# A change to a kernel

A Trainium2 kernel in raw Bass. Each change is traced through the code before it is run; then its result is given, and at the end why.

## The inputs

From the reference program:

~~~python
D_MODEL = 1024
BATCH = 1
SEQ = 256
DEPTH = 2
F32 = jnp.float32
RMS_EPS = 1e-6
NEG = -1e30
N_ATTN_HEADS = 8
ATTN_HEAD_DIM = 64
ATTN_WIDTH = N_ATTN_HEADS * ATTN_HEAD_DIM
REL_BUCKETS = 32
REL_MAX_DIST = 1024
SSD_HEADS = 24
SSD_HEAD_DIM = 64
SSD_INNER = SSD_HEADS * SSD_HEAD_DIM
SSD_GROUPS = 4
SSD_STATE = 128
SSD_CONV = 4
SSD_CHUNK = 128
SSD_XBC = SSD_INNER + 2 * SSD_GROUPS * SSD_STATE
SWA_KV_HEADS = 2
SWA_WINDOW = 128
SWA_BLOCK = 128
GDN_HEADS = 12
GDN_HEAD_DIM = 128
GDN_INNER = GDN_HEADS * GDN_HEAD_DIM
GDN_CONV = 4
GDN_CHUNK = 64
MOBA_BLOCK = 256
MOBA_TOPK = 3
MOBA_QBLOCK = 128
FFN_DIM = 2816
FFN_CONV = 3
MIX_WIDTH = SSD_INNER + ATTN_WIDTH
AB_SIZES = (SSD_INNER, SSD_XBC, SSD_HEADS, ATTN_WIDTH, SWA_KV_HEADS * ATTN_HEAD_DIM, SWA_KV_HEADS * ATTN_HEAD_DIM)
AB_COLS = sum(AB_SIZES)
AB_SPLITS = tuple(int(v) for v in np.cumsum(AB_SIZES)[:-1])
CD_COLS = sum(CD_SIZES)
CD_SPLITS = tuple(int(v) for v in np.cumsum(CD_SIZES)[:-1])
~~~

The reference program's inputs, by name, type and shape:

~~~text
x: float32 [1, 256, 1024]
c: float32 [1, 1024]
rel_bias: float32 [32, 8]
norm_w: float32 [2, 4, 1024]
ada_w: float32 [2, 1024, 6144]
ada_b: float32 [2, 6144]
ab_w_in: float32 [1, 1024, 4888]
ab_w_out: float32 [1, 2048, 1024]
ssd_conv_w: float32 [1, 4, 2560]
ssd_conv_b: float32 [1, 2560]
ssd_dt_bias: float32 [1, 24]
ssd_a_log: float32 [1, 24]
ssd_d: float32 [1, 24]
ssd_norm_w: float32 [1, 1536]
swa_sinks: float32 [1, 8]
cd_w_in: float32 [1, 1024, 7704]
cd_w_out: float32 [1, 2048, 1024]
gdn_conv_w: float32 [1, 4, 4608]
gdn_dt_bias: float32 [1, 12]
gdn_a_log: float32 [1, 12]
gdn_norm_w: float32 [1, 128]
ffn_w_up: float32 [2, 1024, 5632]
ffn_conv_w: float32 [2, 3, 5632]
ffn_conv_b: float32 [2, 5632]
ffn_w_down: float32 [2, 2816, 1024]
~~~

## The kernel

This version passes the check below. Parts that the changes do not touch are left out, as marked.

~~~python
from contextlib import ExitStack
import numpy as np
import concourse.bass as bass
from concourse import mybir
F32 = mybir.dt.float32
F32R = mybir.dt.float32r
ACT = mybir.ActivationFunctionType
ALU = mybir.AluOpType
AX = mybir.AxisListType
ds = bass.ds
P = 128
D_MODEL, SEQ = 1024, 256
DT = D_MODEL // P
NB = SEQ // P
AH, AD = 8, 64
SSD_H, SSD_P, SSD_G = 24, 64, 4
HPG = SSD_H // SSD_G
GH, GD, GC = 12, 128, 64
FT = 2816 // P
NEG = -1e30
EPS_COL = 1e-6
XBC_T, ZT, GQ_T, MIX_T = 20, 12, 36, 16
def layout():
    parts, n = {}, 0
    for name, count in (("dt0", 1), ("conv0", XBC_T), ("q0", 4), ("k0", 1), ("v0", 1), ("z0", ZT), ("out0", MIX_T),
                        ("up0", 2 * FT), ("down0", FT), ("dt1", 1), ("conv1", GQ_T), ("q1", 4), ("k1", 4), ("v1", 4),
                        ("z1", ZT), ("out1", MIX_T), ("up1", 2 * FT), ("down1", FT)):
        parts[name] = (n, count)
        n += count
# ... lines 30 to 34 left out
ADA_GROUPS = [range(m, m + 4) for m in range(52, 72, 4)] + [range(m, m + 2) for m in range(72, ADA_UNITS, 2)]
# ... lines 36 to 39 left out
for _name, _rows in (("c", 8), ("ada_b", 96), ("norm", 64), ("conv0_w", 80), ("conv0_b", 20), ("ssd_norm", 12),
                     ("conv1_w", 144), ("gdn_norm", 1), ("up_w", 264), ("up_b", 88)):
    PRM[_name] = PRM_COLS
    PRM_COLS += _rows
PRM_G = -(-PRM_COLS // P)
ROW = {"dt_bias0": 0, "a_log0": 24, "d": 48, "sinks": 72, "dt_bias1": 80, "a_log1": 92}
# ... lines 46 to 56 stand in the diff
    put = lambda name, v: c.__setitem__((slice(None), slice(CST[name], CST[name] + v.shape[1])), v)
    put("ident", np.eye(P))
    put("ident_wrap", np.eye(P)[:, :64])
    put("ones", np.ones((P, P)))
    put("triu", p <= f)
    put("triu_chunk", (p <= f) & (p // GC == f // GC))
    put("same_chunk", p // GC == f // GC)
    put("keep", np.where(f >= p, -NEG, NEG))
    s, t = p % GC, np.arange(GC)[None, :]
    put("keep_chunk", np.where(t >= s, -NEG, NEG))
    for lv in range(LEVELS):
        b = 1 << lv
        m = (s // (2 * b) == t // (2 * b)) & (s // b % 2 == 0) & (t // b % 2 == 1)
# ... lines 70 to 76 stand in the diff
    r = np.zeros((33, 2, 384), np.float32)
    for v in range(2):
        for i in range(384):
            dist = 255 - i
# ... lines 81 to 85 left out
def build(nc, w_dram, ada_dram, x_dram, prm_dram, row_dram, cst_dram, bucket_dram, rel_dram, scratch, out_dram):
    with ExitStack() as ctx:
        sem = lambda name: ctx.enter_context(nc.semaphore(name))
        cursor = [-(-nc.sbuf_base // 32) * 32]
        def sb(name, shape, dt=F32, at=None):
            size = int(np.prod(shape[1:])) * 4
# ... lines 92 to 100 left out
        KB = 1024
# ... lines 102 to 107 left out
        cst = sb("cst", [P, CST_COLS])
        prm = sb("prm", [P, PRM_G * P])
        rows = sb("rows", [P, ROW_COLS])
# ... lines 111 to 120 left out
        ada_first = sb("ada_first", [P, 4, 8, P], at=arena + 62 * KB)
        ada_mid = sb("ada_mid", [P, 4, 8, P], at=arena + 20 * KB)
        ada_ssd = sb("ada_ssd", [P, 4, 8, P], at=at_hi)
# ... lines 124 to 143 left out
        bucket = sb("bucket", [P, 2, 384], at=arena + 24 * KB)
        rel = sb("rel", [P, 8], at=arena + 20 * KB + PRM_G * 512)
        bias_vec = sb("bias_vec", [P, 2, 384], at=arena + 27 * KB)
        dt_rows = sb("dt_rows", [P, SEQ], at=arena + 60 * KB)
        v_rows = sb("v_rows", [P, SEQ], at=arena + 61 * KB)
        scores = sb("scores", [P, AH, 384], at=at_hi)
# ... lines 150 to 153 left out
        biases = (sb("bias0", [P, AH, SEQ], at=arena + 48 * KB), sb("bias1", [P, AH, SEQ], at=at_hi + 14 * KB))
# ... lines 155 to 186 left out
        PB = [ctx.enter_context(nc.psum_tensor(f"proj{i}", [P, 512], F32)) for i in range(4)]
        AB = [ctx.enter_context(nc.psum_tensor(f"acc{i}", [P, 512], F32)) for i in range(4)]
        BANKS = PB + AB
        ada_ps = AB[3]
        def C(name, a=0, n=None, p0=0, p1=P):
            n = n or 128
            return cst[p0:p1, CST[name] + a:CST[name] + a + n]
        EPS = cst[:, CST["eps"]:CST["eps"] + 1]
# ... lines 195 to 201 stand in the diff
        w_rounded, w_split, w_used = sem("w_rounded"), sem("w_split"), sem("w_used")
        ada_rows_mm, ada_copied = sem("ada_rows_mm"), sem("ada_copied")
        ada_terms, ada_added, mods_read = sem("ada_terms"), sem("ada_added"), sem("mods_read")
        act_step, dve_step = sem("act_step"), sem("dve_step")
        rel_ones, prm_turned, prm_ready, c_ready = (sem(n) for n in ("rel_ones", "prm_turned", "prm_ready", "c_ready"))
        vec_mm, vec_copied = sem("vec_mm"), sem("vec_copied")
        gain_made, g_spread, g_copied = (sem(n) for n in ("gain_made", "g_spread", "g_copied"))
        y_first, y_sqd, y_part, y_root, y_scaled, x_ready = (
            sem(n) for n in ("y_first", "y_sqd", "y_part", "y_root", "y_scaled", "x_ready"))
        x_sq, x_part, x_root, x_diag, x_turned, h_plain, h_scaled, h_rounded, h_ready = (
            sem(n) for n in ("x_sq", "x_part", "x_root", "x_diag", "x_turned", "h_plain", "h_scaled", "h_rounded", "h_ready"))
        z_silu = sem("z_silu")
        dt_read, conv_first, conv_taps, conv_done = (sem(n) for n in ("dt_read", "conv_first", "conv_taps", "conv_done"))
        copied = sem("copied")
        dt_copied, dt_turned, v0_copied, v0_turned = (sem(n) for n in ("dt_copied", "dt_turned", "v0_copied", "v0_turned"))
        up_first, up_taps, gelu_done, prod_done, g_rounded, g_ready = (
            sem(n) for n in ("up_first", "up_taps", "gelu_done", "prod_done", "g_rounded", "g_ready"))
        s_scored, s_biased, s_max, s_exp, s_norm = (sem(n) for n in ("s_scored", "s_biased", "s_max", "s_exp", "s_norm"))
        s_turned, s_copied, s_out, s_rounded, s_ready = (
            sem(n) for n in ("s_turned", "s_copied", "s_out", "s_rounded", "s_ready"))
        gate_abs, gate_exp, gate_ln, gate_ready = (sem(n) for n in ("gate_abs", "gate_exp", "gate_ln", "gate_ready"))
        d_item_mm, d_item, d_cum_mm, d_cum, d_tail, d_xd = (sem(n) for n in ("ssd_item_mm", "ssd_item", "ssd_cum_mm", "ssd_cum", "ssd_tail", "ssd_xd"))
        d_stepped = sem("ssd_stepped")
        d_decay_mm, d_diff, d_decay, d_mmat, d_y_mm, d_y = (
            sem(n) for n in ("ssd_decay_mm", "ssd_diff", "ssd_decay", "ssd_mmat", "ssd_y_mm", "ssd_y"))
        d_gated, d_sq, d_sum, d_root, d_inv, d_spread, d_mix, d_rounded, mix_ready = (
            sem(n) for n in ("ssd_gated", "ssd_sq", "ssd_sum", "ssd_root", "ssd_inv", "ssd_spread", "ssd_mix", "ssd_rounded", "mix_ready"))
        q_sqd, q_summed, q_read, k_sqd, k_root, k_scaled = (
            sem(n) for n in ("q_sqd", "q_summed", "q_read", "k_sqd", "k_root", "k_scaled"))
        v_turned, v_copied, k_turned, k_copied = (sem(n) for n in ("v_turned", "v_copied", "k_turned", "k_copied"))
        g_cum_mm, g_cum, g_tail, g_tot = (sem(n) for n in ("gdn_cum_mm", "gdn_cum", "gdn_tail", "gdn_total"))
        g_decay_mm, g_diff, g_decay, g_gram_mm, g_gram = (
            sem(n) for n in ("gdn_decay_mm", "gdn_diff", "gdn_decay", "gdn_gram_mm", "gdn_gram"))
        i_off, i_y_mm, i_y, i_z_mm, i_zt_mm, i_inv = (
            sem(n) for n in ("inv_off", "inv_y_mm", "inv_y", "inv_z_mm", "inv_zt_mm", "inv_done"))
        g_scaled = sem("gdn_scaled")
        c_ks_mm, c_resid, c_tr_mm, c_vnew, c_o_mm, c_o, c_u_mm, c_state = (
            sem(n) for n in ("scan_ks_mm", "scan_resid", "scan_tr_mm", "scan_vnew", "scan_o_mm", "scan_o", "scan_u_mm", "scan_state"))
        o_ms = sem("o_ms")
        zeroed, resid_zeroed = sem("zeroed"), sem("resid_zeroed")
        o_sqd, o_root, o_scaled, o_turned, o_mixed, o_rounded = (
            sem(n) for n in ("o_sqd", "o_root", "o_scaled", "o_turned", "o_mixed", "o_rounded"))
        o_split = sem("o_split")
# ... lines 245 to 260 left out
        before = {n: max((m for m in freed if m < n and bank_id(m) == bank_id(n)), default=None) for n in freed}
# ... lines 262 to 270 left out
                    for j in range(4, 4 + span):
                        step(4 * i + j, i, j)
            for k in range(min(4, cnt) + span * groups, cnt):
                step(k, 0, k)
        def w_half(n, a):
# ... lines 276 to 281 stand in the diff
            return ring[:, m % size:m % size + count], size
        quad_rows = lambda i: (PB[2 - i % 2] if i < 4 else PB[3] if i > 6 else PB[2] if i == 5 else AB[3])[:, P * (i % 2 + 1):P * (i % 2 + 2)]
        ada_buffer = lambda p: (ada_pairs if 72 <= ADA_GROUPS[p][0] < 92 else ada_sum)[:, p % 2]
        ada_group = lambda m: next(p for p, q in enumerate(ADA_GROUPS) if m in q)
        names = {}
        def S(name, a=0, n=48, p0=0, p1=P):
# ... lines 288 to 292 left out
        def bc(ap, *shape):
            return ap.broadcast_to(list(shape))
# ... lines 295 to 299 left out
        O_BANK = (AB[3], PB[2])
        Y_BANK = (AB[2], AB[3], PB[2])
        POSTS = ("out0", "down0", "out1", "down1")
        G_BANKS = ((PB[0], PB[1]), (PB[1], PB[3]), (PB[0], PB[3]), (PB[1], PB[3]))
        G_ROWS = (g_low, g_low, g_high, g_low)
        ADA_BANK = {"down0": PB[0], "q1": PB[3], "k1": PB[3],
                    "v1": PB[3], "out1": PB[1], "down1": PB[2]}
# ... lines 307 to 313 left out
        def k_tail(name, k):
            if name == "out1":
                return not 2 <= k < 14
            count = {"down0": 20}.get(name, 4)
            return k >= count if isinstance(k, int) else count <= 4
        V_BANK = (PB[0], PB[1])
        OUT_STEPS = [(g, b) for g in range(GH // 4) for b in range(NB)]
        GRAM_BANK = (AB[0], AB[1], AB[3], PB[3], PB[0], PB[3])
        SCAN_O = (PB[1], AB[0], AB[1])
# ... lines 323 to 326 left out
        def _(sp):
            def load_w(n, i=0):
                if n >= 4:
                    sp.wait_ge(w_split, 8 * i + 2 * n - 6)
                sp.dma_start(raw[:, n % 4].rearrange("p (o a) b -> p o (a b)", o=1),
                             w_dram[:, ds(4 * i + n, 1), :]).then_inc(w_landed[n % 4], 16)
            def load_ada(m):
# ... lines 334 to 345 stand in the diff
                        for j in range(4):
                            load_w(n0 + j, i)
                for n in range(n0 + (end - n0) // 4 * 4, end):
                    load_w(n)
            def hankel_load(v):
# ... lines 351 to 372 stand in the diff
            stream(4, n_q0 + 2)
            for k in range(4):
                load_w(n_q0 + 2 + k)
                load_ada(16 + k)
            load_w(n_z0)
            load_w(n_z0 + 1)
            for k in range(4):
                for m in range(20 + 4 * k, 24 + 4 * k):
                    load_ada(m)
                load_w(n_z0 + 2 + k)
            stream(n_z0 + 6, n_z0 + 8)
            sp.wait_ge(s_ready, 4)
            for k in range(4):
                for m in range(36 + 4 * k, 40 + 4 * k):
                    load_ada(m)
# ... lines 388 to 390 left out
            for m in range(52, 60):
                load_ada(m)
            stream(n_up0 + 4, n_down0 + 4)
            for k in range(12):
                load_w(n_down0 + 4 + k)
                if k >= 4:
                    load_ada(56 + k)
            for k in range(8, 12):
                load_w(n_down0 + 8 + k)
                load_ada(60 + k)
            stream(n_down0 + 20, n_q1 - 20)
            sp.wait_ge(x_ready, 6)
            hankel_load(1)
            for m in range(72, 76):
                stream(n_q1 - 20 + 4 * (m - 72), n_q1 - 16 + 4 * (m - 72))
                load_ada(m)
            stream(n_q1 - 4, n_q1 + 4)
            stream(n_q1 + 4, n_q1 + 7)
            for m in (76, 77):
                load_ada(m)
            load_w(n_q1 + 7)
            for m in (78, 79):
                load_ada(m)
            stream(n_q1 + 8, n_out1 + 6)
            sp.wait_ge(c_o, 12)
            for m in range(80, 86):
                load_ada(m)
            stream(n_out1 + 6, n_out1 + 9)
            for k in (0, 2, 4):
                load_ada(86 + k)
                load_ada(87 + k)
# ... lines 422 to 424 left out
            sp.wait_ge(ada_added, 92)
            for m in range(92, 96):
                load_ada(m)
            stream(n_up1 + 4, UNITS)
            for q, (b, c) in enumerate(((0, slice(0, D_MODEL)), (1, slice(0, 512)), (1, slice(512, D_MODEL)))):
                sp.wait_ge(x_ready, 10 + q)
                sp.dma_start(out_dram[:, b, c], x[:, b, c]).then_inc(out_stored, 16)
            sp.wait_ge(out_stored, 48)
        @block.tensor
        def _(pe):
# ... lines 435 to 445 stand in the diff
                last.then_inc(ada_rows_mm, 1)
            def ada_turn(i):
                pe.wait_ge(ada_copied, i + 1)
                mm(PB[3][:, 4 * i:4 * i + 4], ada_rows[:, i % 2], cst[:, CST["ident"]:CST["ident"] + P:32]).then_inc(ada_added, 4)
            def ada_sums(m, bank):
                p = ada_group(m)
                pe.wait_ge(ada_terms, 8 * p + 8)
                for q in range(len(ADA_GROUPS[p])):
                    last = mm(bank[:, m + q:m + q + 1], ada_buffer(p)[:, q], C("ones", 0, 1))
# ... lines 455 to 459 left out
            def project_first(n, norm):
# ... lines 461 to 463 left out
                for t in range(8):
                    a, q = t // 4, t % 4
                    hi, lo, _ = w_half(n, a)
                    if norm and t in (0, 2):
                        turn_x(norm, 1, (2 + t // 2,))
# ... lines 469 to 477 left out
            def turn_dt(layer):
                bank = banks[PARTS[f"dt{layer}"][0]]
                pe.wait_ge(dt_copied, layer + 1)
                for b in range(NB):
                    last = mm(bank[:, SEQ + 24 * b:SEQ + 24 * b + 24], dt_rows[:, b * P:b * P + P], C("ident", 0, 24))
# ... lines 483 to 525 left out
            def accumulate(post, some):
                name = POSTS[post]
                n0, cnt = PARTS[name]
                for k in some:
# ... lines 530 to 532 left out
                    elif k >= 4:
# ... lines 534 to 548 left out
            def spread_gain(post):
                layer, which = post // 2, 2 * (post % 2) + 1
                pe.wait_ge(gain_made, 4 * layer + which + 1)
                for k in range(DT):
                    last = mm(G_BANKS[post][k // 4][:, (k % 4) * P:(k % 4) * P + P], bc(gain[:, layer, which, k:k + 1], P, P), C("ident"))
                last.then_inc(g_spread, 1)
            def turn_x(norm, b, banks_):
                pe.wait_ge(x_diag, 2 * norm + b + 1)
                for m in banks_:
                    for k in (2 * m, 2 * m + 1):
                        last = mm(acc(k)[:, b * P:b * P + P], x[:, b, k * P:k * P + P], diag[:, b])
                    if b:
                        last.then_inc(x_turned, 1)
            def column_sums(out, tile, col, start, stop):
                for b in range(NB):
                    last = mm(out[:, 0:P], tile[:, b * P:b * P + P], C("pick", P - 1 - col - b), start and b == 0, stop)
                return last
            def spread_rows(out, cols):
                for b in range(NB):
                    last = mm(out[:, b * P:b * P + P], bc(cols[:, b:b + 1], P, P), C("ident"))
                return last
            def keep_busy(post, name, count):
# ... lines 571 to 574 left out
                for _ in range(count):
                    mm(banks[n][:, :], C("ident"), cst[:, 0:512])
            def attention(layer):
                n8 = AH * layer
# ... lines 579 to 582 left out
                for h in range(AH):
# ... lines 584 to 587 left out
                    mm(AB[h % 3][:, 0:SEQ], q_[:, 0:P], k_[:, 0:SEQ])
                    mm(AB[h % 3][:, SEQ:SEQ + P], q_[:, P:2 * P], k_[:, 0:P]).then_inc(s_scored, 1)
                    if layer == 0 and h == 2:
                        pe.wait_ge(v0_copied, 1)
                        for b in range(NB):
                            last = pe.transpose(banks[PARTS["v0"][0]][:, SEQ + b * P:SEQ + b * P + P], v_rows[:, b * P:b * P + P], C("ident"))
# ... lines 594 to 657 left out
            def ssd():
# ... lines 659 to 680 left out
                mm(PB[2][:, 48:72], C("ones"), S("da", 0, 24)).then_inc(d_cum_mm, 1)
# ... lines 682 to 730 left out
            def stacks(out, a, b, m):
                for q in range(8):
                    for j in range(2):
                        r = row_half(j)
                        last = mm(out[r, q * GC:q * GC + GC], a[r, 8 * m + q], b[r, 8 * m + q] if b is not None else C("ident_chunk", 0, GC, r.start, r.stop))
                return last
            def query_lengths(n):
                pe.wait_ge(q_sqd, n + 1)
                for e in range(2):
                    for b in range(NB):
                        col = 96 + b * GH + 2 * n + e
                        for j in range(2):
                            t = slice(b * P + (1 - j) * GC, b * P + (2 - j) * GC)
                            last = mm(PB[3][row_half(j), col:col + 1], q_sq[:, n % 3, e, t], C("ones", 0, 1))
                last.then_inc(q_summed, 1)
            def turn_keys(n):
# ... lines 747 to 750 left out
                for q in range(4):
                    b, h = (4 * n + q) // GH, (4 * n + q) % GH
                    last = pe.transpose(AB[n % 4][:, q * P:q * P + P], conv1[:, 12 + h, b * P:b * P + P], C("ident"))
                last.then_inc(k_turned, 1)
            def turn_values(n):
# ... lines 756 to 760 left out
                for q in range(4):
                    b, h = (4 * n + q) // GH, (4 * n + q) % GH
                    last = pe.transpose(AB[(n + 2) % 4][:, q * P:q * P + P], conv1[:, 24 + h, b * P:b * P + P], C("ident"))
                last.then_inc(v_turned, 1)
            def decay_sums():
                pe.wait_ge(gate_ready, 2)
                either = [bc(C("same_chunk", j * GC, 1), P, P) for j in range(2)]
                for q, summed in enumerate([C("triu_chunk"), C("same_chunk")] + either):
                    last = mm(PB[2][:, 24 * q:24 * q + 24], summed, S("da", 0, 24))
                last.then_inc(g_cum_mm, 1)
            def decays(n):
# ... lines 772 to 775 left out
                for q in range(4):
                    last = mm(AB[n % 4][:, q * P:q * P + P], bc(S("da", 4 * n + q, 1), P, P), C("triu_chunk"))
# ... lines 778 to 787 left out
            def gdn():
# ... lines 789 to 865 left out
                for n, (g, b) in enumerate(OUT_STEPS):
# ... lines 867 to 871 left out
                    for q in range(4):
                        last = mm(PB[1 + n % 3][:, q * P:q * P + P], o_tok[:, b, 4 * g + q], C("ident", GC, P))
                    last.then_inc(o_turned, 1)
                accumulate(2, (3,))
            pe.wait_ge(in_landed[0], 16)
            pe.wait_ge(in_landed[1], 16)
            for g in range(PRM_G):
                last = pe.transpose(PB[g // 4][:, (g % 4) * P:(g % 4 + 1) * P], prm_rows[:, g, :], C("ident"))
            last.then_inc(prm_turned, 1)
            pe.wait_ge(c_ready, 1)
            for i in range(4):
# ... lines 883 to 900 stand in the diff
            attention(0)
            ssd()
            accumulate(0, range(4, MIX_T))
            keep_busy(0, "up0", 5)
            turn_x(1, 0, range(4))
            turn_x(1, 1, (0, 1))
# ... lines 907 to 910 left out
            turn_x(2, 0, range(4))
            turn_x(2, 1, (0, 1))
# ... lines 913 to 946 left out
            turn_x(3, 0, range(4))
            turn_x(3, 1, (0, 1))
# ... lines 949 to 952 left out
        def _(act):
# ... lines 954 to 958 left out
            def ada_copy(i):
                act.wait_ge(ada_rows_mm, i + 1)
# ... lines 961 to 1011 left out
            def up(layer):
                base = 2 * FT * layer
                def first(k, i, j, ps):
                    half, s = j % 2, j // 2 % 2
                    col = half * FT + 2 * i + j // 2
                    w = prm[:, ds(PRM["up_w"] + (3 * layer + 2) * 2 * FT + col, 1)]
                    b = prm[:, ds(PRM["up_b"] + layer * 2 * FT + col, 1)]
                    act.activation((yv if half else yg)[:, s], ps, ACT.Identity, bias=b, scale=w).then_inc(up_first, 1)
# ... lines 1020 to 1056 left out
            def mean_squares(norm):
                for b in range(NB):
                    if norm == 0:
                        act.wait_ge(in_landed[2], 16)
# ... lines 1061 to 1091 left out
            def attention(layer):
# ... lines 1093 to 1117 left out
                for h in range(AH):
# ... lines 1119 to 1121 left out
                    act.activation(probs_t[:, h % 4], AB[h % 3][:, 0:384], ACT.Copy).then_inc(s_copied, 1)
# ... lines 1123 to 1131 left out
            def attention_out(layer, t):
                act.wait_ge(s_out, AH * layer + 2 * t + 2)
                act.activation(a_hi[:, 18 + t], O_BANK[t % 2][:, 0:SEQ], ACT.Copy).then_inc(s_rounded, 1)
            def gates(layer):
# ... lines 1136 to 1139 left out
                act.activation(S("a", 0, heads), rows[:, ROW[f"a_log{layer}"]:ROW[f"a_log{layer}"] + heads], ACT.Exp).then_inc(gate_exp, 1)
# ... lines 1141 to 1151 left out
            def ssd():
                flat = lambda ap: ap.rearrange("p a b -> p (a b)")
                def item(m, dst, width=512):
                    act.wait_ge(d_item_mm, m + 1)
                    act.activation(dst, AB[m % 4][:, 0:width], ACT.Copy).then_inc(d_item, 1)
# ... lines 1157 to 1186 left out
                act.activation(group_rms[:, :], PB[2][:, 0:256], ACT.Sqrt, bias=EPS, scale=1.0 / 384).then_inc(d_root, 1)
# ... lines 1188 to 1195 left out
            def key_squares(n):
# ... lines 1197 to 1199 left out
                for q in range(4):
                    act.activation(k_junk[:, q], AB[n % 4][:, q * P:q * P + P], ACT.Square,
# ... lines 1202 to 1210 left out
            def decays(n):
                flat = lambda ap: ap.rearrange("p a b -> p (a b)")
                act.wait_ge(g_diff, n + 1)
                act.activation(flat(egc[:, 4 * n:4 * n + 4]), AB[n % 4][:, :], ACT.Exp)
# ... lines 1215 to 1243 left out
            def key0(k, i, j, ps):
                for kv in range(2):
                    for half in range(2):
                        last = act.activation(att_k[half * AD:half * AD + AD, kv], ps[kv * AD:kv * AD + AD], ACT.Copy)
# ... lines 1248 to 1254 left out
            def mixer(layer):
# ... lines 1256 to 1261 left out
                else:
                    act.wait_ge(conv_done, XBC_T + GQ_T)
                    keys = copy_unit(ACT.Copy, lambda k: att_k[:, k])
                    for k in range(4):
# ... lines 1266 to 1271 left out
                        elif k == 3:
                            tails()
                    for k in range(4):
# ... lines 1275 to 1278 left out
                        elif k == 1:
# ... lines 1280 to 1282 left out
                        elif k == 2:
                            square(3)
                        elif k == 3:
# ... lines 1286 to 1318 left out
        def _(dve):
# ... lines 1320 to 1331 left out
                dve.tensor_tensor(lo, src, hi.bitcast(F32), ALU.subtract).then_inc(w_split, 1)
            def ada_term(m, k, i=0):
                p = ada_group(m)
                count = len(ADA_GROUPS[p])
# ... lines 1336 to 1342 stand in the diff
                else:
                    dve.wait_ge(ada_terms, 8 * p + k + 8 * i)
                    dve.scalar_tensor_tensor(dst, w, c_, dst, ALU.mult, ALU.add).then_inc(ada_terms, 1)
            def stream(name, work=None, after=None, some=None):
                n0, cnt = PARTS[name]
                def step(k, i, j):
# ... lines 1349 to 1370 left out
                    for half in halves:
                        half()
                    if name == "down1" and isinstance(k, int) and k == 3:
                        read_mods(92, 96, PB[2])
# ... lines 1375 to 1392 left out
            def read_dt(layer):
                heads = (SSD_H, GH)[layer]
                dve.wait_ge(dt_turned, layer + 1)
                dve.wait_ge(in_landed[3], 16)
# ... lines 1397 to 1399 left out
                b_ = bc(rows[:, r0:r0 + heads].rearrange("p (a b) -> p a b", a=1), P, 2, heads)
# ... lines 1401 to 1412 left out
            def up(layer):
                base = 2 * FT * layer
                def work(k, i, j, ps, halves):
                    half, s = j % 2, j // 2 % 2
                    y = (yv if half else yg)[:, s]
                    col = half * FT + 2 * i + j // 2
# ... lines 1419 to 1421 left out
                    if half:
# ... lines 1423 to 1448 left out
            def late_gains(name):
                if name == "down0":
                    read_mods(52, 72, PB[0])
                    make_gain(1, 0, 3)
                    make_gain(1, 1, 3)
                elif name == "out1":
                    read_mods(80, 92, PB[1])
                    make_gain(1, 2, 5)
            def post_norm(post):
# ... lines 1458 to 1473 left out
                dve.tensor_scalar(M("y_part", 0, 2), M("y_ms", 0, 2), EPS_COL, None, ALU.add).then_inc(y_part, 1)
# ... lines 1475 to 1480 left out
                if post < 3:
                    unit_x(post + 1, 0)
                    dve.wait_ge(x_ready, 3 * post + 3)
                    dve.tensor_tensor_reduce(x_junk[:, 1, 512:D_MODEL], x[:, 1, 512:D_MODEL], x[:, 1, 512:D_MODEL], 1.0 / D_MODEL, EPS_COL,
                                             ALU.mult, ALU.add, M("x_part", 0, 1)).then_inc(x_part, 1)
            def unit_x(norm, b):
                dve.wait_ge(x_root, 2 * norm + b + 1)
                link(dve.reciprocal(M("x_inv", b, 1), M("x_rms", b, 1)))
                dve.tensor_scalar(diag[:, b], C("ident"), M("x_inv", b, 1), None, ALU.mult).then_inc(x_diag, 1)
# ... lines 1490 to 1511 left out
            def attention(layer):
                n8 = AH * layer
                heads = lambda ap, half: ap.rearrange("p (a b) -> p a b", a=2)[:, :, 4 * half:4 * half + 4]
                dve.wait_ge(hankel_landed, 16 * (layer + 1))
                for h in range(AH):
                    dve.wait_ge(s_scored, n8 + h + 1)
                    dve.tensor_tensor_reduce(scores[:, h, 0:SEQ], AB[h % 3][:, 0:SEQ], biases[layer][:, h], 1.0, -3e38, ALU.add, ALU.max,
                                             S("max", h, 1)).then_inc(s_biased, 1)
                    dve.tensor_tensor_reduce(scores[:, h, SEQ:384], AB[h % 3][:, SEQ:384], biases[layer][:, h, P:SEQ], 1.0, -3e38, ALU.add, ALU.max,
# ... lines 1521 to 1524 left out
                dve.wait_ge(s_biased, 2 * (n8 + AH))
                sink = bc(rows[:, ROW["sinks"]:ROW["sinks"] + 8].rearrange("p (a b) -> p a b", a=1), P, 2, 8)
# ... lines 1527 to 1541 left out
                for h in range(AH):
# ... lines 1543 to 1576 left out
                dve.wait_ge(gate_exp, 4 * layer + 4)
                link(dve.tensor_tensor(S("dt", 0, n), S("um", 0, n), S("ln", 0, n), ALU.add))
                two = lambda t: S(t, 0, n).rearrange("p (a b) -> p a b", a=2)
                a_ = bc(S("a", 0, heads).rearrange("p (a b) -> p a b", a=1), P, 2, heads)
                dve.scalar_tensor_tensor(two("da"), two("dt"), -1.0, a_, ALU.mult, ALU.mult).then_inc(gate_ready, 1)
# ... lines 1582 to 1587 stand in the diff
                for b in range(NB):
                    heads = xs_tok[:, b].rearrange("p (h d) -> p h d", h=24)
                    dve.wait_ge(d_item, 3 * b + 3)
                    dve.tensor_tensor(heads, heads, bc(S("dt", 24 * b, 24).rearrange("p (h d) -> p h d", d=1), P, 24, 64),
                                      ALU.mult).then_inc(d_stepped, 1)
                dve.wait_ge(d_cum_mm, 1)
                link(dve.tensor_copy(S("cum", 0, 48), PB[2][:, 0:48]))
                dve.tensor_tensor(S("tail", 0, 24), PB[2][:, 48:72], S("cum", 0, 24), ALU.subtract).then_inc(d_cum, 1)
# ... lines 1596 to 1601 left out
                def diff(n):
# ... lines 1603 to 1606 left out
                    for q in range(4):
                        last = dve.scalar_tensor_tensor(lmat[:, n % 2, q], AB[n % 2][:, q * P:q * P + P], S("cum", 24 * b + h0 + q, 1),
# ... lines 1609 to 1653 left out
                for g in range(SSD_G):
                    dve.wait_ge(d_spread, g // 2 + 1)
                    for k in range(3 * g, 3 * g + 3):
                        last = dve.scalar_tensor_tensor(y_mix[:, k], y_ssd[:, k], prm[:, PRM["ssd_norm"] + k:PRM["ssd_norm"] + k + 1],
                                                        PB[g // 2][:, (g % 2) * SEQ:(g % 2 + 1) * SEQ], ALU.mult, ALU.mult)
# ... lines 1659 to 1667 left out
            def decay_sums():
                dve.wait_ge(g_cum_mm, 1)
                link(dve.tensor_copy(S("cum", 0, 24), PB[2][:, 0:24]))
                for j in range(2):
                    dve.tensor_copy(S(f"tot{j}", 0, 24), PB[2][:, 48 + 24 * j:72 + 24 * j])
                dve.tensor_tensor(S("tail", 0, 24), PB[2][:, 24:48], S("cum", 0, 24), ALU.subtract).then_inc(g_cum, 1)
            def keys(n):
# ... lines 1675 to 1677 left out
                dve.tensor_tensor(k_tok[:, b, h:h + 4], AB[n % 4][:, :].rearrange("p (a d) -> p a d", a=4),
                                  stack(S("tail", 4 * n, 4), GD), ALU.mult).then_inc(k_copied, 1)
            def scaled_beta():
                dve.wait_ge(k_sqd, 24)
                link(dve.tensor_scalar(S("k_inv", 0, 24), S("k_sum", 0, 24), EPS_COL, None, ALU.add))
                link(dve.reciprocal(S("k_inv", 0, 24), S("k_inv", 0, 24)))
                link(dve.tensor_tensor(S("beta", 0, 24), S("beta", 0, 24), S("k_inv", 0, 24), ALU.mult))
            def value_tiles(n):
# ... lines 1686 to 1688 left out
                dve.tensor_tensor(v_tok[:, b, h:h + 4], AB[(n + 2) % 4][:, :].rearrange("p (a d) -> p a d", a=4),
                                  stack(S("k_len", 4 * n, 4), GD), ALU.mult).then_inc(v_copied, 1)
            def decays(n):
                keep = bc(C("keep_chunk", 0, GC).rearrange("p (a d) -> p a d", a=1), P, 4, GC)
                dve.wait_ge(g_decay_mm, n + 1)
                ps = AB[n % 4][:, :].rearrange("p (a d) -> p a d", a=4)
# ... lines 1695 to 1699 left out
            def query_lengths():
                dve.wait_ge(q_summed, 6)
                dve.tensor_scalar(S("o_eps", 0, 24), PB[3][:, 96:120], EPS_COL, EPS_COL * GD, ALU.add, ALU.mult).then_inc(q_read, 1)
# ... lines 1703 to 1706 left out
            def systems(m):
                ident = bc(C("ident_chunk", 0, GC).rearrange("p (a d) -> p a d", a=1), P, 8, GC)
# ... lines 1709 to 1718 left out
                dve.tensor_tensor(inv_t[:, s8], ident, off[:, s8], ALU.subtract)
            def gdn():
                ident = bc(C("ident_chunk", 0, GC).rearrange("p (a d) -> p a d", a=1), P, 8, GC)
# ... lines 1722 to 1724 left out
                for lv in range(LEVELS):
                    if lv == 0:
                        for m in range(3):
                            s8 = slice(8 * m, 8 * m + 8)
                            dve.wait_ge(i_y_mm, m + 1)
                            dve.tensor_tensor(inv[:, s8], ident, three(BANKS[m]), ALU.subtract).then_inc(i_inv, 1)
# ... lines 1731 to 1809 left out
                for n, (g, b) in enumerate(OUT_STEPS):
# ... lines 1811 to 1817 left out
                    dve.scalar_tensor_tensor(o_t[:, n % 3], PB[1 + n % 3][:, :].rearrange("p (a t) -> p a t", a=4),
# ... lines 1819 to 1823 left out
            def mixer(layer):
# ... lines 1825 to 1829 left out
                if layer:
                    for k in range(4):
# ... lines 1832 to 1834 left out
                        elif k == 1:
                            decay_sums()
                        elif k == 3:
# ... lines 1838 to 1853 left out
                    read_mods(72, 80, PB[3])
# ... lines 1855 to 1857 left out
                if layer == 0:
# ... lines 1859 to 1861 left out
                    read_mods(16, 52, PB[3])
# ... lines 1863 to 1866 left out
                    gdn()
                stream(f"out{layer}", some=range(2 if layer else 6, MIX_T))
            dve.memset(rel[32:33, :], 1.0).then_inc(rel_ones, 1)
            dve.wait_ge(prm_turned, 1)
# ... lines 1871 to 1882 stand in the diff
            split_half(0, 1)
            pre_norm(0, PARTS["dt0"][0])
            split_half(1, 0)
            split_half(1, 1)
# ... lines 1887 to 1909 left out
def unit_columns(w, first, count, width=P):
    v = w[:, first:first + count * width].reshape(8, P, count, width)
    return v.transpose(1, 2, 0, 3).reshape(P, count, 8 * P)
# ... lines 1913 to 1916 left out
def kernel(**inputs):
    import concourse.bacc as bacc
    from concourse.bass_utils import run_bass_kernel_spmd
    v = {k: np.asarray(a) for k, a in inputs.items()}
    zeros = np.zeros((D_MODEL, P - 24), np.float32)
    def out_units(w):
        return unit_rows(np.concatenate([w[12 * P:], w[:12 * P]]))
    def mixer_units(w, n_z, n_conv, n_att, gates_at, z_at, conv_at, att_at, wide):
        gates = np.concatenate([w[:, gates_at:gates_at + 24], zeros], axis=1)
        return ([unit_columns(gates, 0, 1), unit_columns(w, conv_at, n_conv), unit_columns(w, att_at, n_att)]
                + ([unit_wide(w, wide)] if wide else []) + [unit_columns(w, z_at, n_z)])
    def ffn_units(layer):
        w = v["ffn_w_up"][layer]
        both = np.stack([unit_columns(w, 0, FT), unit_columns(w, FT * P, FT)], axis=2)
        return [both.reshape(P, 2 * FT, 8 * P), unit_rows(v["ffn_w_down"][layer])]
    ab, cd = v["ab_w_in"][0], v["cd_w_in"][0]
    w_stream = np.ascontiguousarray(np.concatenate(
        mixer_units(ab, ZT, XBC_T, 6, 4096, 0, 1536, 4120, None) + [out_units(v["ab_w_out"][0])] + ffn_units(0)
        + mixer_units(cd, ZT, GQ_T, 8, 6144, 4608, 0, 6168, 7192) + [out_units(v["cd_w_out"][0])] + ffn_units(1), axis=1))
    ada_stream = np.ascontiguousarray(np.concatenate([unit_columns(v["ada_w"][layer], 0, 48) for layer in range(2)], axis=1))
    prm = np.concatenate([v[k].reshape(-1, P) for k in ("c", "ada_b", "norm_w", "ssd_conv_w", "ssd_conv_b", "ssd_norm_w",
                                                        "gdn_conv_w", "gdn_norm_w", "ffn_conv_w", "ffn_conv_b")])
    prm = np.concatenate([prm, np.zeros((PRM_G * P - PRM_COLS, P), np.float32)]).reshape(PRM_G, P, P).transpose(1, 0, 2)
    rows = np.concatenate([v[k].reshape(1, -1) for k in ("ssd_dt_bias", "ssd_a_log", "ssd_d", "swa_sinks", "gdn_dt_bias",
                                                         "gdn_a_log")], axis=1)
    arrays = {
        "w_stream": w_stream, "ada_stream": ada_stream,
        "x_tiles": np.ascontiguousarray(v["x"][0].reshape(NB, P, D_MODEL).transpose(1, 0, 2)),
        "prm": np.ascontiguousarray(prm), "rows": np.ascontiguousarray(rows),
        "constants": constants(), "buckets": bucket_rows(), "rel_bias": np.ascontiguousarray(v["rel_bias"]),
# ... lines 1947 to 1949 left out
    scratch = nc.dram_tensor("bias_scratch", (AH, 2, 384), F32).ap()
# ... lines 1951 to 1954 left out
    return np.ascontiguousarray(got.transpose(1, 0, 2)).reshape(1, SEQ, D_MODEL)
~~~

## The check

Each version is built for the chip and then run in the instruction-level simulator with its race detector on. The run must end, and the outputs must be finite and agree with the reference within bounds. A version can fail by a data race, a semaphore race, a deadlock, NaN or inf, wrong values, a read of memory that it has not written, or a refusal by the build. The simulator fills memory that was never written with NaN and refuses most reads of bytes that still belong to an earlier tile.

## Change 1, to the kernel above

~~~diff
--- before.py
+++ after.py
@@ -46,11 +46,12 @@
 ROW_COLS = 104
 LEVELS = 6
 CST, CST_COLS = {}, 0
-for _name, _n in (("ident", 128), ("ident_wrap", 64), ("ones", 128), ("triu", 128), ("triu_chunk", 128), ("same_chunk", 128),
+for _name, _n in (("ident", 128), ("ident_wrap", 64), ("eps", 2), ("ones", 128), ("triu", 128), ("triu_chunk", 128), ("same_chunk", 128),
                   ("keep", 128), ("keep_chunk", 64), ("level", LEVELS * 64),
-                  ("ident_chunk", 64), ("pick", 255), ("eps", 1)):
+                  ("ident_chunk", 64), ("pick", 255)):
     CST[_name] = CST_COLS
     CST_COLS += _n
+CST_FIRST = CST["ones"]
 def constants():
     c = np.zeros((P, CST_COLS), np.float32)
     p, f = np.arange(P)[:, None], np.arange(P)[None, :]
@@ -70,7 +71,7 @@
         c[:, CST["level"] + lv * GC:CST["level"] + (lv + 1) * GC] = m
     put("ident_chunk", s == t)
     put("pick", np.broadcast_to(np.arange(255) == 127, (P, 255)))
-    put("eps", np.full((P, 1), EPS_COL))
+    put("eps", np.full((P, 2), EPS_COL))
     return c
 def bucket_rows():
     starts = [0, 1, 2, 3, 4, 5, 6, 7, 8, 9, 10, 11, 12, 13, 14, 15, 16, 21, 27, 35, 46, 59, 77, 99, 128, 166, 216]
@@ -195,7 +196,9 @@
         acc = lambda k: AB[k // 2][:, (k % 2) * SEQ:(k % 2 + 1) * SEQ]
         y_bank = lambda a, b: AB[2 * b + a]
         tile_at = lambda k: 18 + k if k < 4 else k - 4
-        in_landed = [sem(f"in_landed{i}") for i in range(5)]
+        in_landed = [sem(f"in_landed{i}") for i in range(6)]
+        ada_early = sem("ada_early")
+        ada_mids, ada_late = sem("ada_mids"), sem("ada_late")
         bias_vec_stored, hankel_landed, out_stored = sem("bias_vec_stored"), sem("hankel_landed"), sem("out_stored")
         w_landed = [sem(f"w_landed{i}") for i in range(4)]
         ada_landed = [sem(f"ada_landed{i}") for i in range(8)]
@@ -276,6 +279,8 @@
             s = (2 * n + a) % 4
             return w_hi[:, s], w_lo[:, s], raw[:, n % 4, 4 * a:4 * a + 4]
         def ada_slots(m, count=1):
+            if 8 <= m < 16:
+                return (ada_first if m < 12 else ada_ssd)[:, m % 4:m % 4 + count], 16
             units_ = next(q for q in ADA_RINGS if m in q)
             size = ADA_RINGS[units_]
             ring = ada_long if size == 8 else ada_out1 if size == 6 else ada_ssd if units_[0] == 36 else ada_mid if m in ADA_MID else ada_first
@@ -334,12 +339,14 @@
                 slot, size = ada_slots(m)
                 if 24 <= m < 36:
                     sp.wait_ge(ada_rows_mm, m // 4 - 1)
+                elif 8 <= m < 16:
+                    pass
                 elif any(m in q and m - size in q for q in ADA_RINGS) and not 16 <= m < 24:
                     if m - size in ADA_SUMMED:
                         sp.wait_ge(ada_terms, 8 * ada_group(m - size) + 8)
                     else:
                         sp.wait_ge(ada_rows_mm, (m - size) // 4 + 1)
-                sp.dma_start(slot.rearrange("p o a b -> p o (a b)"), ada_dram[:, m:m + 1, :]).then_inc(ada_landed[m % 8], 16)
+                sp.dma_start(slot.rearrange("p o a b -> p o (a b)"), ada_dram[:, m:m + 1, :]).then_inc(ada_mids if 8 <= m < 12 else ada_landed[m % 8], 16)
             def stream(n0, end):
                 if end - n0 >= 4:
                     with sp.Fori(0, (end - n0) // 4) as i:
@@ -351,22 +358,26 @@
                 src = bass.AP(tensor=scratch.tensor, offset=v * 384, ap=[[1, P], [768, AH], [1, SEQ]])
                 sp.dma_start(biases[v][:, :, :], src).then_inc(hankel_landed, 16)
             sp.dma_start(prm_rows[:, :, :], prm_dram).then_inc(in_landed[0], 16)
-            sp.dma_start(cst[:, :], cst_dram).then_inc(in_landed[1], 16)
+            sp.dma_start(cst[:, 0:CST_FIRST], cst_dram[:, 0:CST_FIRST]).then_inc(in_landed[1], 16)
             for m in range(4):
                 load_ada(m)
-            sp.dma_start(x[:, :, :], x_dram).then_inc(in_landed[2], 16)
-            for m in range(4, 8):
-                load_ada(m)
-            sp.dma_start(rows[:, :], row_dram.broadcast_to([P, ROW_COLS])).then_inc(in_landed[3], 16)
             sp.dma_start(bucket[0:33, :, :], bucket_dram).then_inc(in_landed[4], 16)
             sp.dma_start(rel[0:32, :], rel_dram).then_inc(in_landed[4], 16)
-            for m in range(8, 16):
+            sp.dma_start(x[:, :, :], x_dram).then_inc(in_landed[2], 16)
+            for m in range(4, 12):
                 load_ada(m)
+            for half in range(2):
+                for m in range(12, 16):
+                    sp.dma_start(ada_slots(m)[0][:, :, 4 * half:4 * half + 4].rearrange("p o a b -> p o (a b)"),
+                                 ada_dram[:, m:m + 1, 4 * half * P:4 * half * P + 4 * P]).then_inc(ada_late if half else ada_early, 16)
             for n in range(4):
                 load_w(n)
             sp.wait_ge(vec_copied, 1)
             sp.dma_start(scratch, bias_vec[0:AH, :, :]).then_inc(bias_vec_stored, 16)
+            sp.dma_start(rows[:, :], row_dram.broadcast_to([P, ROW_COLS])).then_inc(in_landed[3], 16)
+            sp.dma_start(cst[:, CST_FIRST:CST_COLS], cst_dram[:, CST_FIRST:CST_COLS]).then_inc(in_landed[5], 16)
             sp.wait_ge(bias_vec_stored, 16)
+            sp.wait_ge(ada_rows_mm, 2)
             hankel_load(0)
             n_q0, n_z0, n_out0, n_up0, n_down0, n_q1, n_out1, n_up1 = (
                 PARTS[q][0] for q in ("q0", "z0", "out0", "up0", "down0", "q1", "out1", "up1"))
@@ -435,11 +446,21 @@
             def mm(out, a, b, start=True, stop=True):
                 return pe.matmul(out, a, b, start=start, stop=stop, skip_group_check=True)
             def ada_quad(i):
-                for m in range(4 * i, 4 * i + 4):
-                    pe.wait_ge(ada_landed[m % 8], 16 * (m // 8 + 1))
+                def landed():
+                    if i in (2, 3):
+                        pe.wait_ge((ada_mids, ada_late)[i - 2], 64)
+                        return
+                    for m in range(4 * i, 4 * i + 4):
+                        pe.wait_ge(ada_landed[m % 8], 16 * (m // 8 + 1 - (m >= 16)))
+                if i == 3:
+                    pe.wait_ge(ada_early, 64)
+                else:
+                    landed()
                 if i >= 2:
                     pe.wait_ge(ada_copied, i - 1)
                 for k in range(8):
+                    if i == 3 and k == 4:
+                        landed()
                     for j in range(4):
                         last = mm(quad_rows(i)[32 * j:32 * j + 32, :], bc(c_cols[:, k:k + 1], P, 32), ada_slots(4 * i + j)[0][:, 0, k],
                                   k == 0, k == 7)
@@ -883,18 +904,20 @@
                 ada_quad(i)
                 if i:
                     ada_turn(i - 1)
+                if i == 0:
+                    pe.wait_ge(in_landed[4], 32)
+                    pe.wait_ge(rel_ones, 1)
+                    for v in range(2):
+                        last = mm((PB[0], AB[0])[v][0:AH, 0:384], rel[0:33, :], bucket[0:33, v, :])
+                    last.then_inc(vec_mm, 1)
                 if i == 1:
-                    turn_x(0, 0, range(4))
-                    turn_x(0, 1, range(4))
-            pe.wait_ge(in_landed[4], 32)
-            pe.wait_ge(rel_ones, 1)
-            for v in range(2):
-                last = mm(PB[2 * v][0:AH, 0:384], rel[0:33, :], bucket[0:33, v, :])
-            last.then_inc(vec_mm, 1)
+                    pe.wait_ge(vec_copied, 1)
+                if i in (1, 2):
+                    turn_x(0, i - 1, range(4))
             ada_turn(3)
-            pe.wait_ge(vec_copied, 1)
             project_first(PARTS["dt0"][0], 0)
             project("conv0")
+            pe.wait_ge(in_landed[5], 16)
             project("q0")
             project("k0")
             project("v0")
@@ -1336,7 +1359,7 @@
                 dst, w, c_ = ada_buffer(p)[:, 0:count], ada_slots(m, count)[0][:, :, k], c_cols[:, k:k + 1]
                 if k == 0:
                     for q in range(count):
-                        dve.wait_ge(ada_landed[(m + q) % 8], 16 * (m // 8 + 1) + 8 * i)
+                        dve.wait_ge(ada_landed[(m + q) % 8], 16 * (m // 8) + 8 * i)
                     if p >= 2:
                         dve.wait_ge(ada_added, ADA_GROUPS[p - 2][-1] + 1 + 4 * i)
                     dve.tensor_scalar(dst, w, c_, None, ALU.mult).then_inc(ada_terms, 1)
@@ -1582,6 +1605,7 @@
             def ssd():
                 gates(0)
                 dve.wait_ge(in_landed[3], 16)
+                dve.wait_ge(in_landed[5], 16)
                 for half in range(2):
                     r = slice(half * 64, half * 64 + 64)
                     link(dve.tensor_copy(S("d", 0, 12, half * 64, half * 64 + 64), rows[r, ROW["d"] + half:ROW["d"] + 24:2]))
@@ -1871,12 +1895,12 @@
             dve.tensor_copy(prm[:, 0:512], PB[0][:, :])
             dve.tensor_copy(prm[:, 512:PRM_G * P], PB[1][:, 0:PRM_G * P - 512]).then_inc(prm_ready, 1)
             dve.wait_ge(c_ready, 1)
+            dve.wait_ge(vec_mm, 1)
+            for v in range(2):
+                last = dve.tensor_copy(bias_vec[0:AH, v], (PB[0], AB[0])[v][0:AH, 0:384])
+            last.then_inc(vec_copied, 1)
             unit_x(0, 0)
             unit_x(0, 1)
-            dve.wait_ge(vec_mm, 1)
-            for v in range(2):
-                last = dve.tensor_copy(bias_vec[0:AH, v], PB[2 * v][0:AH, 0:384])
-            last.then_inc(vec_copied, 1)
             read_mods(0, 16, PB[3])
             make_gain(0, 0, 1)
             split_half(0, 0)
~~~

### Trace

1. The hunks in order.
   - Constants: `eps` widens to 2 columns and moves ahead of `ones`; `CST_FIRST` is new; `put("eps")` widens.
   - Semaphores: `in_landed[5]`, `ada_early`, `ada_mids`, `ada_late`.
   - `ada_slots`: units 8..11 go to `ada_first`, 12..15 to `ada_ssd`.
   - `load_ada`: no wait for 8..15; 8..11 count on `ada_mids`.
   - SP prologue: `cst` split, `bucket`/`rel` earlier, `rows` later, 12..15 in halves, extra wait `ada_rows_mm` 2 before `hankel_load(0)`.
   - PE `ada_quad`: new waits.
   - PE prologue: relative-bias product after quad 0 into PB[0] and AB[0]; `turn_x(0, 1)` at i = 2; wait on `in_landed[5]` before `q0`.
   - DVE `ada_term`: threshold lowered by 16.
   - DVE `ssd`: wait on `in_landed[5]`.
   - DVE prologue: bias copy before `unit_x`.

2. Constant layout. ident 0..127, ident_wrap 128..191, eps 192..193, ones from 194, so `CST_FIRST` is 194. The first DMA brings ident and eps; `put` writes two columns into a two-column field, and `EPS` still takes one. The two DMA destinations are disjoint column ranges. Widths add to one more column in all, 4 bytes per partition.

3. Does anything read columns from 194 before the second DMA? PE early uses are `ident` (parameter transposes, `ada_turn`, `turn_dt`) and `diag` from `C("ident")`. `ones` and `triu` serve ssd, `query_lengths` and `ada_sums` (groups from unit 52), all after `q0`, where PE has waited for 16; `pick` serves only `column_sums`, which nothing calls. `keep_busy` reads `cst[:, 0:512]` only after `accumulate(0, ...)`. DVE in `ssd` waits before its masks; `gates(0)` ahead of it shows only S columns. The printed ACT lines use only EPS, whose first use on ACT is in left-out lines; EPS remains in the piece that counts on `in_landed[1]`. Closed on printed lines.

4. `rows` now lands after `vec_copied`. `read_dt` has `dve.wait_ge(in_landed[3], 16)`, `ssd` too. ACT's `a_log` exp has its preceding lines left out, its wait, if any, among them. `vec_copied` needs no `rows`, so no cycle arises.

5. Counts on `ada_landed`. Sem 0: unit 0 gives 16, unit 8 no longer counts, unit 16 gives 32. PE for m = 16: 16*(2+1-1) = 32, right; m = 0: 16. DVE for m = 52: sem 4 gets units 4, 20, 28, 36, 44, 52, i.e. 96, and 16*(52//8) = 96. For m = 95: 16*11 = 176, against units 7, 23, ..., 95, eleven of them. Right.

6. `ada_mids` gets four DMAs, 64; `(ada_mids, ada_late)[0]` waits for 64. The halves of 12..15 give `ada_early` 64 and `ada_late` 64. Quad 3 waits early, reads k = 0..3 (columns 0..511 of each unit), and at k = 4 calls `landed()`, waiting `ada_late` 64. Each wait is for the full total of all DMAs on that semaphore, so no partial sum of 16 engine increments can satisfy it; the Trainium skill's DMA page warns of exactly such partial sums. Shapes: destination [P,1,512], source 512 columns. Fine.

7. Can the unguarded DMAs of 8..15 overwrite something live? `ada_first` is arena 62..78 KB, `ada_ssd` is at `at_hi`. Known early tenants: PRM_COLS is 777, PRM_G 7, so `rel` is at 23.5 KB, `bucket` 24..27, `bias_vec` 27..30. None touches 62..78. The ring for units 0..7 is left out; the deleted need for a distance-8 wait and the size-8 ring `ada_long` fit it. `x_junk`, written by the early mean squares, has its address left out. No printed line shows an overlap.

8. Reuse of those slots: units 16.. are loaded after `stream(4, n_q0 + 2)`. `load_w(4)` waits `w_split` 2, which DVE gives after `read_mods(0, 16, PB[3])`, hence after all four quads. So quads 2 and 3 have been read before `ada_first` is refilled. `scores` at `at_hi` comes later still.

9. `bias_vec` is now written while quad 1 is live. 27..30 KB against `ada_long`, 32 KB whose base is left out; 30..62 KB would just fit between `bias_vec` and `ada_first`. `hankel_load(0)` writes 48..56 KB and now waits `ada_rows_mm` 2, covering units 0..7, the only ones left in that ring. Consistent.

10. PSUM. Are PB[0] and AB[0] free at i = 0? PB[0] held parameter transposes read by DVE. PE waits `c_ready` first; quad 1 writes PB[1], the later of the two DVE copies, under the same cover, so PB[0] is covered at least as well if that cover holds. ACT's line giving `c_ready` is left out. Quad 0 sits in PB[2], read by ACT's copy; the product no longer touches PB[2]. AB[0] is next written by `turn_x(0, 0)`, and PE waits `vec_copied` 1 before it. PB[0] is next written by projections, after the same wait. Bank conflicts are closed there.

11. Progress. PE: quad 0, then `in_landed[4]` 32 (SP issues both unconditionally), `rel_ones` (DVE's first instruction), product. DVE: `c_ready`, `vec_mm`, copies, then `unit_x`. PE i = 1: `vec_copied`, then `x_diag` 1; i = 2: `x_diag` 2. ACT would block only if it took `x_turned` ahead of the second `ada_copy`, since `turn_x(0, 1)` now follows `ada_turn(1)`. The scaled normalisation needs gains from `read_mods(0, 16)`, hence all four copies; ACT's order is left out, but that dependence makes such an early wait unlikely. SP at `vec_copied` has already issued all of 0..15, so the quads never wait on it. SP's `ada_rows_mm` 2 needs only quads 0 and 1.

12. `turn_x` b = 1 still increments `x_turned` once per bank, four in all, with b = 0 written earlier on PE, whose matmuls complete in order. Quad groups share no bank with `turn_x`, so no `first_mm` disturbs an open sum.

13. Weighing. No printed line breaks. The riskiest new access is the unguarded load of units 8..15 into `ada_first` and `ada_ssd`, closed at its far end by `w_split` behind `read_mods(0, 16)`, and by addresses that no printed early tenant shares. The second is `bias_vec` written early. The forecast is that the version should pass, with a residual chance of a race through an unprinted alias.

Verdict before the run: it passes the check (chance of passing: 77 in 100).

### Result

The version passed the check. It also gave the right result on a Trainium2 chip.

## Why change 1 passed

A near version failed with a data race:

~~~text
RaceCondition: Single-core race (core 0)
WRITE(bias0_97) without proper synchronization with prior op READ(ada_long_68) which is PE instruction #43, but this WRITE is only synchronized with PE instructions through #41. The current op is SDMA packets on HWDGE queue of SP (qSPDynamicHW) engines 0,1,2,3,4,5,6,7,8,9,10,11,12,13,14,15 (#32 on engine 0).
Prior Instruction I-915 :  PE Matmult out=[dt.float32@proj1_set+16640:[[512, 32], [1, 128]]] in=[dt.float32@ada_long_68_set+5120:[[8192, 128], [1, 128]], dt.float32@c_cols_60_set:[[8, 128], [0, 32]]] start_tensor_calc=True stop_tensor_calc=False tile_size=(128, 32) tile_position=(0, 32) 
[cut]
~~~

From that version to this one:

~~~diff
--- before.py
+++ after.py
@@ -378,4 +378,5 @@
             sp.dma_start(cst[:, CST_FIRST:CST_COLS], cst_dram[:, CST_FIRST:CST_COLS]).then_inc(in_landed[5], 16)
             sp.wait_ge(bias_vec_stored, 16)
+            sp.wait_ge(ada_rows_mm, 2)
             hankel_load(0)
             n_q0, n_z0, n_out0, n_up0, n_down0, n_q1, n_out1, n_up1 = (
~~~

The easiest place to break is `hankel_load(0)`. It writes `bias0`, 8 KB from arena + 48 KB, over bytes of `ada_long`.

Before the change the product that increments `vec_mm` stood after all four quads, so SP's chain `vec_copied`, `bias_vec_stored` also implied that every quad had been read. The change puts that product after quad 0, so the chain then proves quad 0 only.

The near version stopped there. Its message names a PE read at element 5120 of `ada_long`, which is 5 * 1024: unit 5, k = 0. The output `proj1` + 16640 is 32 * 512 + 256, the j = 1 strip of `quad_rows(1)`. Counting PE matmuls and transposes, 7 parameter transposes, 32 in quad 0 and 2 products make #41, the one that increments `vec_mm`; j = 1 of quad 1 is #43. Both numbers match the message.

The added `sp.wait_ge(ada_rows_mm, 2)` waits for the last matmul of quad 1. That suffices because `ada_slots` now sends units 8..15 to `ada_first` and `ada_ssd`, leaving only units 0..7 in `ada_long` this early. The Trainium skill's TensorE page states that matmuls complete in program order.

The deciding rule, that a reader must be ordered before an aliasing write, comes from the message. The chip run was right; the near version on a chip was not run.

The trace in hindsight. The forecast was right. Step 9 decided it: `hankel_load(0)` writes 48..56 KB and waits for `ada_rows_mm` 2, which covers units 0..7. Step 9 took the base of `ada_long` from a fit ("would just fit"), since that line is left out; the message confirms that `bias0` and `ada_long` overlap. Step 13 did not rank this write among its riskiest, and no step said that the moved product had removed the old cover. Steps 3, 4, 7, 10 and 11 rested partly on left-out lines: the first use of EPS on ACT, the wait before the `a_log` exp, the address of `x_junk`, the giver of `c_ready`, and the order on ACT. The pass settles these doubts for the simulator.

To carry over. When a product is moved earlier, list every write that relied on its semaphore to prove that other reads had ended, and check that each aliased buffer's last reader is still covered by a wait.
